# A change to a kernel

A Trainium2 kernel in raw Bass. Each change is traced through the code before it is run; then its result is given, and at the end why.

## The inputs

From the reference program:

~~~python
D_MODEL = 1024
BATCH = 1
SEQ = 256
DEPTH = 2
MEM_LEN = 256
EPS = 1e-6
Q_BLOCK = 128
A_HEADS = 8
A_QK_DIM = 64
A_V_DIM = 2 * A_QK_DIM
A_WIDTH = A_HEADS * A_V_DIM
B_WIDTH = D_MODEL // 2
CONV_W = 3
C_HEADS = 12
C_DIM = 128
C_WIDTH = C_HEADS * C_DIM
X_HEADS = 4
X_DIM = 128
X_WIDTH = X_HEADS * X_DIM
EVEN_MIX = A_WIDTH + B_WIDTH + X_WIDTH
ODD_MIX = C_WIDTH + X_WIDTH
EVEN_IN = 4 * A_WIDTH + 4 * B_WIDTH + 2 * X_WIDTH
ODD_IN = 4 * C_WIDTH + C_HEADS + 2 * X_WIDTH
DEPTH_2 = 1
GRID_W = 64
CTX_LEN = 256
HEAD_DIM = 64
ATTN_HEADS = 8
ATTN_KV_HEADS = 2
GQA_GROUP = ATTN_HEADS // ATTN_KV_HEADS
RET_HEADS = 8
ATTN_WIDTH = ATTN_HEADS * HEAD_DIM
KV_WIDTH = ATTN_KV_HEADS * HEAD_DIM
RET_WIDTH = RET_HEADS * HEAD_DIM
MIX_WIDTH = ATTN_WIDTH + RET_WIDTH
IN_PROJ_WIDTH = ATTN_WIDTH + 2 * KV_WIDTH + 4 * RET_WIDTH
FFN_HIDDEN = -(-8 * D_MODEL // (3 * 256)) * 256
N_MOD = 6
QBLOCK = 128
RET_CHUNK = 128
ROPE_BASE = 10000.0
ATTN_SCALE = HEAD_DIM ** -0.5
def setup_inputs(seed=0):
    out = dict(first_inputs(seed))
    for name, value in second_inputs(seed + 1).items():
        if name != "x":
            out[name + "_2"] = value
    return out
def setup_inputs(seed=0):
    import zlib
    import numpy as np
    out = dict(_drawn_inputs(seed))
    spreads = {}
    factors = {'e_norm_g': 3.112,
     'e_a_q_norm_g': 8.0,
     'e_a_k_norm_g': 8.0,
     'e_a_out_norm_g': 7.789,
     'e_b_conv_b': 8.0,
     'e_x_q_norm_g': 8.0,
     'e_x_k_norm_g': 8.0,
     'e_mem_norm_g': 8.0,
     'o_norm_g': 8.0,
     'o_c_q_norm_g': 8.0,
     'o_c_k_norm_g': 8.0,
     'o_x_q_norm_g': 8.0,
     'o_x_k_norm_g': 8.0,
     'o_mem_norm_g': 8.0,
     'g_post_mix_2': 200.0,
     'g_pre_ffn_2': 86.31,
     'g_post_ffn_2': 190.879,
     'q_norm_g_2': 64.0,
     'k_norm_g_2': 64.0,
     'ctx_2': 3.382,
     'c_ctx_2': 3.86,
     'b_mod_2': 8.0,
     'g_pre_mix_2': 8.0,
     'ret_decay_fwd_2': 8.0,
     'ret_decay_bwd_2': 8.0}
    for name, (base, spread) in spreads.items():
        noise = np.random.default_rng([zlib.crc32(name.encode()), seed]).standard_normal(out[name].shape)
        drawn = base * np.exp(spread * noise) if base else spread * noise
        out[name] = __import__('jax').numpy.asarray(drawn.astype(out[name].dtype))
    for name, factor in factors.items():
        out[name] = (out[name] * factor).astype(out[name].dtype)
    return out
~~~

## The kernel

This version passes the check below. Parts that the changes do not touch are left out, as marked.

~~~python
import math
from contextlib import ExitStack
import numpy as np
import concourse.bass as bass
from concourse import mybir
F32 = mybir.dt.float32
F32R = mybir.dt.float32r
ACT = mybir.ActivationFunctionType
ALU = mybir.AluOpType
AX = mybir.AxisListType
P = 128
D = 1024
T = 256
NT = T // P
KT = D // P
CW = 512
# ... lines 17 to 30 left out
def constants():
# ... lines 32 to 39 left out
    pos = np.arange(T).reshape(NT, P).T.astype(np.float32)
    parts["expo"] = np.concatenate([pos + 1, T - pos, T - 1 - pos, pos], axis=1)
    at, out = 0, []
# ... lines 43 to 46 left out
    first = np.concatenate(out, axis=1)
# ... lines 48 to 57 left out
    return first, ret, np.ascontiguousarray(np.concatenate([cc, ss], axis=1))
# ... lines 59 to 65 left out
        self.kind, self.on, self.free = kind, {}, {}
        self.panel, self.sub, self.h, self.src, self.dst, self.waits = panel, sub, h, src, dst, waits
# ... lines 68 to 70 left out
        self.what, self.after, self.rows, self.chunk, self.u, self.ctx = what, after, rows, chunk, u, ctx
        self.prev, self.mod_read, self.bias_done, self.which, self.mod_sb = prev, mod_read, bias_done, which, mod_sb
        self.v_evac, self.g, self.rope_done, self.qfb, self.prev_o = v_evac, g, rope_done, qfb, prev_o
        self.qkT_sb, self.m_ready, self.am_ready, self.ret_sb = qkT_sb, m_ready, am_ready, ret_sb
        self.gate_ready, self.first, self.sq_ready = gate_ready, first, sq_ready
# ... lines 76 to 78 left out
        self.w, self.col, self.ncols, self.src, self.orient, self.kts = w, col, ncols, src, orient, kts
# ... lines 80 to 82 left out
        self.first, self.last = first, last
        self.pair, self.by_k = None, None
# ... lines 85 to 90 left out
        self.gain, self.rows, self.part, self.base, self.kT_sb = gain, rows, part, base, kT_sb
# ... lines 92 to 94 left out
class Plan:
    def __init__(self):
        self.steps = []
        self.count = {}
# ... lines 99 to 101 left out
        self.src = {}
        self.tile_ready = {}
        self.later = {}
        self.pos = 0
# ... lines 106 to 109 left out
        self.chunks = []
        self.pending = {}
        self.put_off = []
    def tick(self, st, *names):
        for n in names:
            self.count[n] = self.count.get(n, 0) + 1
            st.on[n] = self.count[n]
        if "ms_ready" in names and st.kind != "pv":
            st.ms_before, self.stat_ms = self.stat_ms, st.on["ms_ready"]
    def step(self, kind, **kw):
        st = Step(kind, **kw)
        self.steps.append(st)
        return st
    def uses(self, st, bank, by):
        st.free[bank] = self.busy.get(bank)
        self.busy[bank] = (by, st.on[by])
    def next_acc(self, st, by):
        st.acc = self.acc_uses % 2
# ... lines 128 to 130 left out
    def panel(self, w, col, ncols, src, evac, orient="tok", kts=KT, opened=False, order=None, put_off=False, heads_first=False, **kw):
# ... lines 132 to 156 left out
    def parts(self, pan, first, end):
        subk = PAIRK if pan.orient == "pair" else SUBK
        for k0 in range(first, end, subk):
            nk = min(subk, end - k0)
            first = pan.done == 0
# ... lines 162 to 205 left out
    def at(self, pos, make, rank=0):
        self.later.setdefault(max(pos, self.pos), []).append((rank, len(self.steps), make))
# ... lines 208 to 214 left out
        st = self.step("rows_norm", src=src, dst=dst, waits=waits, both=both, summed=summed)
# ... lines 216 to 223 left out
    def transposed(self, norm, key, scale, bias=None, pos=None, banks=("s0", "s1", "tp", "o")):
# ... lines 225 to 243 left out
        def after(make):
# ... lines 245 to 249 left out
        st = self.step("rows_T0", xn=xn, ready=ready[0])
# ... lines 251 to 269 left out
        a.pair, b.pair = "first", a
# ... lines 271 to 274 left out
        st = self.step("mix_rows", part=t, summed=ends, which=which, mod_sb=mod_sb)
# ... lines 276 to 282 left out
        st = self.step("mix_add", part=rows.part, first=rows)
# ... lines 284 to 286 left out
        st = self.step("row_stat", part=add.part, first=add)
# ... lines 288 to 291 left out
        st = self.step("row_scale", part=stat.part, first=stat)
        self.tick(st, "rows_ready", "rows_act")
        return st
    def head(self, h, pos, gap=4):
# ... lines 296 to 342 left out
        def due(at, make, rank=0):
# ... lines 344 to 352 left out
    def grouped(self, pos, q, lat):
        units = [Unit(n) for n in range(8)]
        def scores(x):
# ... lines 356 to 412 left out
    def residual(self):
        return [(n, self.count[n]) for n in ("resid_done", "post_done") if n in self.count]
    def load(self, what, after=0, rows=0):
        st = self.step("load", what=what, after=after, rows=rows)
        self.tick(st, "loaded_" + what)
        return st
    def mod(self, pos, chunk, ctx=False, gap=2):
        pos = max(pos, self.pos)
# ... lines 421 to 427 stand in the diff
        def out():
# ... lines 429 to 436 stand in the diff
        if chunk in GATE_CHUNKS:
            self.summed[chunk] = done
# ... lines 439 to 444 stand in the diff
            self.tick(st, "gate_ps", "gate_sb")
            self.uses(st, "tp", "gate_sb")
            self.chunks.append(chunk)
        self.at(max(pos, self.pos), rows, 2)
def make_plan(stop=None):
    pl = Plan()
# ... lines 451 to 457 left out
    st = pl.norm_rows("g0", "g0", ("loaded_x0", 16), ("loaded_x1", 16), both=True)
# ... lines 459 to 469 left out
    for chunk in range(4):
# ... lines 471 to 492 left out
    st = pl.step("conv", gate=ev.on["gate_ready"])
    pl.tick(st, "ytmp_ready", "yhi_ready", "y_ready")
    for k in range(8, 12):
        pl.tile_ready[k] = st.on["y_ready"]
# ... lines 497 to 503 left out
    st = pl.norm_rows("h", "gates", both=True, summed=outs)
# ... lines 505 to 507 left out
    pl.tile_ready = {}
    W = "o_w_in"
    pl.panel(W, 6144, 12, "x", "forget", "row")
    def forget_turn():
        st = pl.step("forget_turn")
        pl.tick(st, "forget_ps", "forget_in")
        pl.uses(st, "o", "forget_in")
        pl.step("forget_log")
    pl.at(pl.pos, forget_turn)
    def forget_sum():
        st = pl.step("forget_sum")
# ... lines 519 to 524 stand in the diff
    for chunk in (6, 7, 8, 9, *GATE_CHUNKS[:2]):
        m = pl.mod(m, chunk)
    pl.panel(W, 6668, CW, "x", "gate", "col", tile=12)
# ... lines 528 to 537 stand in the diff
            assert not pl.pending["g2"]
            pl.load("ctx", after=pl.count["o_ps"])
            pl.load("rope", after=pl.count["o_ps"])
# ... lines 541 to 543 left out
        evs.append(pl.panel(W, 3072 + CW * g, CW, "x", "copy", dst=(buf, 2)))
# ... lines 545 to 551 left out
        b = heads("C", buf, evs, b, 4, 4 * g, gap=3 if g == 2 else 4, rows=masked)
        pl.panel(W, 4608 + CW * g, CW, "x", "gate", "col", tile=4 * g)
    assert not pl.pending["g0"]
    pl.load("post_mix", after=pl.count["o_ps"], rows=pl.count["rt_ps"])
    assert m <= pl.pos + 4, (m, pl.pos)
    pl.gate_row(pl.pos + 6, 4)
    pl.gate_row(pl.pos + 9, 5)
    V = "w_in_2"
# ... lines 560 to 569 stand in the diff
    if stop == 2:
        pl.flush()
        pl.step("store")
        return finish(pl)
    pl.load("ret", after=pl.count["o_ps"])
    st = pl.norm_rows("h", "gates", both=True, summed=[o.panel.ev for o in outs])
    pl.step("decays")
    pl.panel(V, 1280, CW, "side", "copy", dst=("g2", 0))
# ... lines 578 to 582 left out
    pl.tile_ready = {}
# ... lines 584 to 586 left out
    def ctx_state():
        st = pl.step("ctx_state", v_evac=v_evac)
# ... lines 589 to 601 left out
    def gqa_kT():
        st = pl.step("gqa_kT", ready=[("rope_done", lat.on["rope_done"])])
# ... lines 604 to 626 left out
    pl.tile_ready = {}
    pl.pair_last()
    rows, add, stat, scaled = {}, {}, {}, {}
    rows[0] = pl.mix_rows(outs, 0, 0, pl.count["gate_sb"])
    add[0] = pl.mix_add(rows[0])
    rows[1] = pl.mix_rows(outs, 1, 0, pl.count["gate_sb"])
# ... lines 633 to 660 left out
def retention(pl, rq, pos):
    ready = [("rope_done", rq[1].on["rope_done"]), ("v_evac", rq[2].on["v_evac"])]
    turned, queries, scores, out = {}, {}, {}, {}
    def ret_q():
        st = pl.step("ret_q", rope_done=pl.count["rope_done"])
# ... lines 666 to 686 left out
        st = pl.step("ret_norm", half=half, ret_sb=pl.count["ret_sb"])
# ... lines 688 to 690 left out
        st = pl.step("ret_out", half=half, gate_ready=pl.gated[4])
# ... lines 692 to 699 left out
        pl.at(pos + n, lambda n=n: beside(n))
        if n % 2 == 0 and n > 0:
            pl.at(pos + n, lambda n=n: ret_norm(n // 2 - 1), 2)
# ... lines 703 to 709 stand in the diff
        if st.kind == "split":
            out.append(st)
            held = [(n - 1, kind, x) for n, kind, x in held]
        rest = []
        for n, kind, x in held:
            needed = st.kind not in PASSABLE and not (st.kind == "rows_norm" and not st.both) \
                or (st.kind in ("PT", "oT") and x.h and x.h is st.h)
# ... lines 717 to 731 left out
        elif st.kind in ("evac_normrope", "conv") or (st.kind == "evac_rope" and not st.panel.put_off) \
# ... lines 733 to 735 left out
def finish(pl):
# ... lines 737 to 744 left out
    for st in pl.steps:
# ... lines 746 to 757 left out
    for st in out:
# ... lines 759 to 767 left out
        elif st.kind == "mod":
            if st.part == 0:
                mod_load = Load(len(raws), "w_mod", st.u * RAWK * P, RAWK, st.chunk * CW, CW, None)
                raws.append(mod_load)
            st.raw = mod_load
            st.raw.read = ("mod_read", st.on["mod_read"])
# ... lines 774 to 780 stand in the diff
forget_sb forget_ps logf_ready logf_e cum_ps cum_sb cum_sb2 cum_out rows_in mask0 mask1
gq_ps gq_sb gs_ps g_max g_exp g_p gPT_ps gPT_sb go_ps
kfb_ready state_ps state_sb kT_ps kT_sb qfb_ready m_arg m_exp m_ready am_ready ret_sb ret_mid rn_ready
post_done t0_done mcol_done cols_ps cols_sb gains_ready lam_in lam_exp tanh_c lg_exp dec_arg dec_exp setup_pool gate_ps gate_sb logf_a
taps_done dve_chain act_chain pool_chain stored""".split()
def program(nc, w, out, stop=None):
    first_c, ret_c, rope_c = constants()
    pl = make_plan(stop)
    ctx = ExitStack()
    with ctx:
        place = [(nc.sbuf_base + 31) // 32 * 32]
        def sb(name, shape, dtype=F32, at=None):
# ... lines 793 to 814 left out
        gates = sb("gates", [P, 16, T])
        h_res = sb("h_res", [P, NT, D])
        pbuf = sb("pbuf", [P, 768])
# ... lines 818 to 823 stand in the diff
        negcum = sb("negcum", [P, 4, T])
# ... lines 825 to 830 stand in the diff
        cst = sb("cst", [P, nfirst])
        rows1, rows2 = macc[:, 0, 0:P], macc[0:9, 0, P:2 * P]
        cols = sb("cols", [P, P + 9])
# ... lines 834 to 837 left out
        modc = sb("modc", [P, 2, 48])
# ... lines 839 to 858 left out
        ident = const("ident")
        ones = const("tri", P, 2 * P)
# ... lines 861 to 867 left out
        kfb = gflat[:, 2048:4096].rearrange("p (t h f d) -> p t h f d", t=NT, h=8, f=2)
# ... lines 869 to 884 left out
        tp = ctx.enter_context(nc.psum_tensor("tp", [P, CW], F32))
        opsum = ctx.enter_context(nc.psum_tensor("opsum", [P, CW], F32))
        S = {n: ctx.enter_context(nc.semaphore(n)) for n in SEMS}
# ... lines 888 to 918 left out
        def _(sp):
            for t in range(NT):
                sp.dma_start(rows_of["g0"][:, t, :], w["x"][0, t * P:(t + 1) * P, :]).then_inc(S[f"loaded_x{t}"], 16)
            for r in pl.raws:
# ... lines 923 to 925 left out
                src = w[r.w][r.row:r.row + r.nk * P, r.col:r.col + r.ncols].rearrange("(k p) n -> p k n", p=P)
# ... lines 927 to 929 left out
            for t in range(NT):
                sp.wait_ge(S[name], pl.count[name] - (t == 0 and name == "post_done"))
# ... lines 932 to 936 left out
        def _(pe):
            mm, tr = nc.tensor.matmul, nc.tensor.transpose
            def wait(pair):
                if pair:
                    pe.wait_ge(S[pair[0]], pair[1])
# ... lines 942 to 961 left out
            def sub(st):
# ... lines 963 to 976 left out
                    tok_tile(s.pair, 1).then_inc(S["sub_done"], 1)
# ... lines 978 to 1002 left out
                last.then_inc(S["sub_done"], 1)
            def setup(st):
                pe.wait_ge(S["loaded_rows"], 16 * 3)
                tr(tp[:, 0:P], rows1, ident)
                mm(tp[:, P:P + 9], rows2, ident[0:9, 0:9], is_transpose=True).then_inc(S["cols_ps"], 1)
            def rows_T(st):
                wait(st.free[st.bank])
                for pair in st.ready:
                    wait(pair)
# ... lines 1012 to 1018 left out
            def rows_T0(st):
                for b in ("s0", "s1", "tp", "o"):
                    wait(st.free[b])
# ... lines 1022 to 1031 left out
            def qkT_(st):
                h = st.h
                wait(st.free["tp"])
                for pair in h.ready:
                    wait(pair)
# ... lines 1037 to 1042 left out
            def scores(st):
                h = st.h
                pe.wait_ge(S["qkT_sb"], st.qkT_sb)
                for b in h.banks:
                    wait(st.free[b])
# ... lines 1048 to 1059 left out
            def PT(st):
                h = st.h
                pe.wait_ge(S["p_ready"], st.p_ready)
                wait(st.free["tp"])
# ... lines 1064 to 1070 left out
            def pv(st):
                h = st.h
                pe.wait_ge(S["PT_sb"], st.PT_sb)
                wait(st.free["o"])
                for pair in h.ready:
                    wait(pair)
# ... lines 1077 to 1085 left out
                else:
                    mm(opsum[:, 0:T], v[:, 0, :], ptb[:, 0:T], start=True, stop=False)
                    last = mm(opsum[:, 0:T], v[:, 1, :], ptb[:, T:2 * T], start=False, stop=True)
                last.then_inc(S["o_ps"], 1)
            def oT(st):
                pe.wait_ge(S["on_ready"], st.on_ready)
                wait(st.free["tp"])
                tr(tp[:, 0:P], ytok[:, 0:P], ident)
                tr(tp[:, P:T], ytok[:, P:T], ident).then_inc(S["oT_ps"], 1)
# ... lines 1095 to 1106 stand in the diff
                mm(tp[:, :], ones, macc[:, st.chunk % 2, :], start=True, stop=True).then_inc(S["gate_ps"], 1)
            def forget_turn(st):
                pe.wait_ge(S["forget_sb"], 1)
                wait(st.free["o"])
                for t in range(NT):
                    last = tr(opsum[:, 12 * t:12 * t + 12], cumT[:, t * P:(t + 1) * P], ident[0:12, 0:12])
                last.then_inc(S["forget_ps"], 1)
            def forget_sum(st):
                pe.wait_ge(S["logf_ready"], st.on["logf_ready"])
                wait(st.free["o"])
# ... lines 1117 to 1123 left out
            def ctx_state(st):
                pe.wait_ge(S["kfb_ready"], 4)
                pe.wait_ge(S["v_evac"], st.v_evac)
                wait(st.free["o"])
# ... lines 1128 to 1133 left out
            def g_q(st):
                for pair in st.ready:
                    wait(pair)
                wait(st.free[("tp", "o")[st.half]])
# ... lines 1138 to 1144 left out
            def g_scores(st):
# ... lines 1146 to 1148 left out
                for b in ("s0", "s1"):
                    wait(st.free[b])
# ... lines 1151 to 1154 left out
            def g_PT(st):
                x = st.h
                pe.wait_ge(S["g_p"], x.norm.on[("g_p0", "g_p")[st.part]])
                wait(st.free["tp"])
# ... lines 1159 to 1161 left out
            def g_pv(st):
                x = st.h
                pe.wait_ge(S["gPT_sb"], st.PT_sb)
                wait(st.free.get("o"))
                for pair in st.ready:
                    wait(pair)
# ... lines 1168 to 1173 left out
            def gqa_kT(st):
                for pair in st.ready:
                    wait(pair)
                wait(st.free["tp"])
# ... lines 1178 to 1180 left out
            def ret_T(st):
                wait(st.free["tp"])
                for pair in st.ready:
                    wait(pair)
                for i in (0, 1):
                    src = grp("g1", i).rearrange("p (t n) -> p t n", t=NT)
# ... lines 1187 to 1189 left out
            def ret_T2(st):
                wait(st.free["tp"])
# ... lines 1192 to 1196 left out
            def ret_scores(st):
                pe.wait_ge(S["qkT_sb"], st.qkT_sb)
                wait(st.free["s0"])
                wait(st.free["s1"])
# ... lines 1201 to 1205 left out
            def ret_pv(st):
                pe.wait_ge(S["am_ready"], st.am_ready)
                pe.wait_ge(S["qkT_sb"], st.qkT_sb)
                wait(st.free["o"])
# ... lines 1210 to 1218 left out
            def ret_out(st):
                pe.wait_ge(S["rn_ready"], st.on["rn_ready"])
                wait(st.free["tp"])
                for k in range(2):
                    for t in range(NT):
                        kk = 2 * st.half + k
# ... lines 1225 to 1231 stand in the diff
            for st in pl.steps:
                if st.kind in does:
                    does[st.kind](st)
        @block.scalar
        def _(act):
# ... lines 1237 to 1239 left out
            act.dma_start(macc[:, 0, 0:P], w["vec_rows"][0:P, :]).then_inc(S["loaded_rows"], 16)
            act.dma_start(cst[:, 0:n_id], w["const_first"][:, 0:n_id]).then_inc(S["loaded_rows"], 16)
            act.dma_start(macc[0:9, 0, P:2 * P], w["vec_rows"][P:P + 9, :]).then_inc(S["loaded_rows"], 16)
# ... lines 1243 to 1245 left out
            def wait(pair):
                if pair and pair[1] > 0:
                    act.wait_ge(S[pair[0]], pair[1])
            def link(ins):
                chain[0] += 1
                ins.then_inc(S["act_chain"], 1)
                act.wait_ge(S["act_chain"], chain[0])
# ... lines 1253 to 1256 left out
            def before_squares(st):
                wait(("ms_ready", st.ms_before))
                wait(st.free["scr"])
# ... lines 1260 to 1265 left out
            def split(st):
                s = st.sub
                raw_wait(act, s.raw)
                if s.i >= SPLIT_SLOTS:
                    act.wait_ge(S["sub_done"], s.i - SPLIT_SLOTS + 1)
                n = s.panel.ncols
                nc.scalar.copy(slab(whi, s.i % SPLIT_SLOTS, 0, s.nk, n),
                               slab(raw, s.raw.i % RAW_SLOTS, s.koff, s.nk, n)).then_inc(S["hi_ready"], 1)
# ... lines 1274 to 1289 left out
            def rows_T(st):
# ... lines 1291 to 1299 left out
                wait(("mcol_done", st.ready_cols))
                b = scale_cols(st.bias)
                tmp = scr[:, st.q % 2 * CW:st.q % 2 * CW + CW].rearrange("p (k t) -> p k t", t=T)
                for dst in (hi, tmp):
                    if dst is tmp:
                        wait(st.free["scr"] if st.q == 0 else ("rt_lo", st.on["rt_lo"] - 2))
# ... lines 1306 to 1310 left out
            def rows_Tk(st):
# ... lines 1312 to 1316 left out
                wait(("mcol_done", st.ready_cols))
                f(hi, x, ACT.Identity, scale=a, bias=b)
                if k == 0:
                    wait(st.free["scr"])
# ... lines 1321 to 1323 left out
            def mix_rows(st):
                for i, x in enumerate(st.summed):
                    if st.part == 0:
                        wait(("t0_done", x.on["t0_done"]))
                        wait(st.free["scr"])
                    else:
                        act.wait_ge(S["sub_done"], x.done)
# ... lines 1331 to 1333 left out
            def row_stat(st):
                wait(("post_done", st.first.on["post_done"]))
                wait(st.free["scr"])
                f(scr[:, :], h_res[:, st.part, :], ACT.Square, accum_out=stat(st, 0)[:, 0:1]).then_inc(S["sq_ready"], 1)
            def row_scale(st):
                wait(("rstd_ready", st.first.on["rstd_ready"]))
                f(rows_of["gates"][:, st.part, CW:D], h_res[:, st.part, CW:D], ACT.Copy, scale=stat(st.first, 2)[:, 0:1])\
                    .then_inc(S["rows_act"], 1)
            def evac_resid(st):
                wait(st.free["scr"])
# ... lines 1344 to 1371 left out
            def conv(st):
# ... lines 1373 to 1379 left out
            def forget_sum(st):
                wait(("cum_sb", 1))
                nc.scalar.mul(cumT, opsum[0:12, 64:64 + T], -1.0).then_inc(S["cum_sb2"], 1)
            def qkT_(st):
# ... lines 1384 to 1388 left out
                f(qkT[:, 1, :], tp[:, T:2 * T], ACT.Copy).then_inc(S["qkT_sb"], 1)
# ... lines 1390 to 1405 left out
            def PT(st):
# ... lines 1407 to 1409 left out
                nc.scalar.copy(ptb[:, 0:n], tp[:, 0:n]).then_inc(S["PT_sb"], 1)
            def pv(st):
# ... lines 1412 to 1419 left out
                else:
                    wait(("ytmp_ready", st.on["ytmp_ready"]))
                    nc.scalar.copy(yhi[:, h.tile, :], ytmp[:, :]).then_inc(S["yhi_ready"], 1)
            def oT(st):
                wait(("ytmp_ready", st.on["ytmp_ready"]))
                nc.scalar.copy(yhi[:, st.h.tile, :], ytmp[:, :]).then_inc(S["yhi_ready"], 1)
# ... lines 1426 to 1431 left out
            def ctx_state(st):
                wait(("state_ps", 1))
                nc.scalar.mul(sfb, opsum[:, :].rearrange("p (h d) -> p h d", h=8), 0.125).then_inc(S["state_sb"], 1)
            def evac_kv(st):
                act.wait_ge(S["sub_done"], st.done)
# ... lines 1437 to 1442 left out
            def g_q(st):
# ... lines 1444 to 1447 left out
            def g_exps(st):
                x = st.h
                wait(("g_max", x.scores.on["g_max"]))
# ... lines 1451 to 1455 left out
            def g_PT(st):
# ... lines 1457 to 1460 left out
            def g_pv(st):
                if st.h.t == 1:
                    wait(("go_ps", st.on["go_ps"]))
                    nc.scalar.copy(yhi[:, st.h.j, :], opsum[:, 0:T]).then_inc(S["yhi_ready"], 1)
            def gqa_kT(st):
                wait(("kT_ps", 1))
                nc.scalar.copy(kT2[:, :], tp[:, :]).then_inc(S["kT_sb"], 1)
            def ret_T(st):
# ... lines 1469 to 1471 left out
                f(qkT[:, 1, :], tp[:, T:2 * T], ACT.Copy).then_inc(S["qkT_sb"], 1)
            def ret_T2(st):
                wait(("qkT_ps", st.on["qkT_ps"]))
                wait(("o_ps", st.prev_o))
                nc.scalar.copy(qfbT, tp[:, :].rearrange("p (a t) -> p a t", t=T)).then_inc(S["qkT_sb"], 1)
            def ret_exp(st):
# ... lines 1478 to 1489 left out
            def ret_out(st):
                wait(("ytmp_ready", st.on["ytmp_ready"]))
                k = 4 + 2 * st.half
                nc.scalar.copy(yhi[:, k:k + 2, :], scr[:, 0:512].rearrange("p (k t) -> p k t", t=T))\
                    .then_inc(S["yhi_ready"], 1)
# ... lines 1495 to 1503 stand in the diff
                f(scr[:, 0:CW], acc2(st.acc)[:, 0, :], ACT.Square, accum_out=mixsq[:, st.c, 0:1])\
                    .then_inc(S["sq_ready"], 1)
# ... lines 1506 to 1512 left out
            def evac_ff(st):
                act.wait_ge(S["sub_done"], st.done)
                if st.kind == "evac_ffa":
                    wait(("gate_ready", st.on["gate_ready"] - 1))
                else:
                    wait(st.free["scr"])
                nc.scalar.copy(half_of(st), acc2(st.acc)[:, :, T:2 * T]).then_inc(S["ff_lo"], 1)
# ... lines 1520 to 1524 left out
            def late_two(st):
                st = st.first
                if st.kind == "evac_ffb":
                    wait(("ytmp_ready", st.on["ytmp_ready"]))
                    nc.scalar.copy(y_part(st.tiles[0], 2, 0), half_of(st)).then_inc(S["yhi_ready"], 1)
            does = {"setup_gains": setup_gains, "split": split, "rows_norm": rows_norm, "rows_T": rows_T, "rows_Tk": rows_Tk,
# ... lines 1531 to 1542 left out
        def _(dve):
            tt, ts, stt = nc.vector.tensor_tensor, nc.vector.tensor_scalar, nc.vector.scalar_tensor_tensor
            chain = [0]
            def wait(pair):
                if pair and pair[1] > 0:
                    dve.wait_ge(S[pair[0]], pair[1])
            def link(ins):
                chain[0] += 1
                ins.then_inc(S["dve_chain"], 1)
                dve.wait_ge(S["dve_chain"], chain[0])
# ... lines 1553 to 1584 left out
            def split(st):
                s, n = st.sub, st.sub.panel.ncols
                dve.wait_ge(S["hi_ready"], s.i + 1)
                slot = s.i % SPLIT_SLOTS
                tt(slab(wlo, slot, 0, s.nk, n), slab(raw, s.raw.i % RAW_SLOTS, s.koff, s.nk, n),
                   slab(whi, slot, 0, s.nk, n).bitcast(F32), ALU.subtract).then_inc(S["lo_ready"], 1)
# ... lines 1591 to 1597 left out
            def rows_norm(st):
# ... lines 1599 to 1606 left out
                dst, src = rows_of[st.dst], rows_of[st.src]
                for c in (slice(0, CW), slice(CW, D)):
                    ts(dst[:, 0, c], src[:, 0, c], stat(st, 2)[:, 0:1], None, ALU.mult).then_inc(S["rows_ready"], 1)
            def rows_norm_late(st):
                wait(("rstd_ready", st.on["rstd_ready"]))
                dst, src = rows_of[st.dst], rows_of[st.src]
# ... lines 1613 to 1649 left out
            def conv_taps(st):
# ... lines 1651 to 1663 left out
            def conv_mul(st):
# ... lines 1665 to 1668 left out
            def conv(st):
# ... lines 1670 to 1684 left out
            def evac_forget(st):
                dve.wait_ge(S["sub_done"], st.done)
                nc.vector.tensor_copy(cumT, acc[0:12, 2 * st.acc, 0:T]).then_inc(S["forget_sb"], 1)
            def forget_turn(st):
# ... lines 1689 to 1695 left out
            def forget_sum(st):
# ... lines 1697 to 1701 left out
            def scores(st):
# ... lines 1703 to 1716 left out
                if h.type == "C":
                    wait(("PT_ps", st.prev_pt))
                    wait(("mask1", h.rows["mask1"]))
# ... lines 1720 to 1751 left out
            def pv(st):
# ... lines 1753 to 1763 left out
            def g_scores(st):
# ... lines 1765 to 1767 left out
            def g_norm(st):
# ... lines 1769 to 1774 left out
            def g_pv(st):
# ... lines 1776 to 1785 left out
            def oT(st):
# ... lines 1787 to 1792 left out
            def mod(st):
                raw_wait(dve, st.raw)
                wait(("mod_read", st.prev))
# ... lines 1796 to 1801 stand in the diff
                    m = macc[:, v if st.ctx else st.chunk % 2, :]
                    if k == 0:
                        ins = ts(m, src, c, None, ALU.mult)
                    else:
                        ins = stt(m, src, c, m, ALU.mult, ALU.add)
                ins.then_inc(S["mod_read"], 1)
            def gate_rows(st):
                c, i = st.chunk, st.chunk >= 6
                at = slice((c % 2) * CW, (c % 2 + 1) * CW)
                dve.wait_ge(S["loaded_post_ffn" if i else "loaded_post_mix"], 16 * 2)
                wait(("gate_ps", st.on["gate_ps"]))
                g, b = post_gain[i][:, at], gate_bias[i][:, at]
# ... lines 1814 to 1822 stand in the diff
                    last = stt(mcol[name][:, :], modc[:, v, at:at + 8], 1.0, cols[:, ROW[g]:ROW[g] + 8],
                               ALU.add, ALU.mult)
                last.then_inc(S["mcol_done"], 1)
                wait(("mcol_done", st.on["mcol_done"]))
            def rope_tables(st):
# ... lines 1828 to 1859 left out
            def evac_rope(st):
                dve.wait_ge(S["sub_done"], st.done)
                wait(st.free["scr"])
# ... lines 1863 to 1906 left out
            def kfb_(st):
                wait(("dec_exp", 1))
                wait(("v_evac", st.v_evac))
                decayed(kfb, grp("g2", 0), 2, st.q // 2, st.q % 2).then_inc(S["kfb_ready"], 1)
# ... lines 1911 to 1916 left out
            def ret_arg(st):
                h = st.h
                dve.wait_ge(S["loaded_ret"], 16)
                wait(("lg_exp", 1))
                dve.wait_ge(S["sub_done"], st.after)
# ... lines 1922 to 1927 left out
            def ret_two(st):
                wait(("m_exp", st.h + 1))
                stt(ret_d[:, st.h, :], ident, 1.0, ret_d[:, st.h, :], ALU.add, ALU.mult).then_inc(S["m_ready"], 1)
# ... lines 1931 to 1960 left out
            def evac_mix(st):
                dve.wait_ge(S["sub_done"], st.done)
                wait(("gate_sb", st.mod_sb))
                c = slice(st.c * CW, (st.c + 1) * CW)
                tt(mixed[:, 1, c], acc2(st.acc)[:, 1, :], post_gain[st.which][:, c], ALU.mult).then_inc(S["v_evac"], 1)
                wait(("sq_ready", st.on["sq_ready"] - 1))
                tt(mixed[:, 0, c], acc2(st.acc)[:, 0, :], post_gain[st.which][:, c], ALU.mult).then_inc(S["v_evac"], 1)
            def mix_rows(st):
                t, n = st.part, len(st.summed)
                wait(("gate_sb", st.mod_sb))
                for i, x in enumerate(st.summed):
# ... lines 1972 to 1978 left out
                    tt(mixed[:, t, c], acc2(x.acc)[:, t, :], post_gain[st.which][:, c], ALU.mult).then_inc(S["v_evac"], 1)
# ... lines 1980 to 1988 left out
            def row_scale(st):
                wait(("rstd_ready", st.first.on["rstd_ready"]))
# ... lines 1991 to 2023 left out
            does = {"setup": setup, "setup_gains": setup_gains, "split": split, "rows_norm": rows_norm,
# ... lines 2025 to 2038 left out
        def _(pool):
            def wait(pair):
                if pair and pair[1] > 0:
                    pool.wait_ge(S[pair[0]], pair[1])
            groups_of = {"rows_norm": NT, "evac_norm": 16, "evac_normrope": 16, "evac_ctxkv": 4, "evac_latkv": 4,
                         "pv": NT, "ret_norm": 8, "mix_rows": 1, "row_stat": 1}
            def rstd(st):
                n = 1024 // st.gs if st.kind == "evac_norm" else groups_of[st.kind]
                i = 3 * (st.on["rstd_ready"] % 3)
                ms, to = (pv_stat[:, i, :] for i in (1, 2)) if st.kind == "pv" else (small[:, i + k, 0:n] for k in (1, 2))
                wait(("ms_ready", st.on["ms_ready"]))
                nc.gpsimd.tensor_tensor(to, ms, half_neg[:, 0:n], ALU.pow).then_inc(S["rstd_ready"], 1)
            def forget_sum(st):
                wait(("cum_sb2", 1))
                pool.dma_start(scratch, cumT).then_inc(S["cum_out"], 16)
# ... lines 2054 to 2059 stand in the diff
                for dst, src, name in ((negcum0[:, :, :], negcum[:, :, 0:P], "mask0"),
# ... lines 2061 to 2066 stand in the diff
                    .then_inc(S["loaded_h"], 16)
            def load(st):
                wait(("o_ps", st.after))
                wait(("rt_ps", st.rows))
# ... lines 2071 to 2081 left out
                else:
                    i = st.what == "post_ffn"
                    pool.dma_start(post_gain[i], w["g_post_ffn_2" if i else "g_post_mix_2"].to_broadcast([P, D]))\
                        .then_inc(s, 16)
                    row = ROW["b_mod"] + (40 if i else 16)
                    pool.dma_start(gate_bias[i].rearrange("p (r n) -> p r n", n=P),
# ... lines 2088 to 2094 stand in the diff
                if st.kind in groups_of and "rstd_ready" in st.on:
                    rstd(st)
_INS = ["x", "mem", "e_norm_g", "e_w_in", "e_w_out", "e_a_q_norm_g", "e_a_k_norm_g", "e_a_lambda",
# ... lines 2098 to 2128 left out
    named.update(const_first=first_c, const_ret=ret_c, const_rope=rope_c)
# ... lines 2130 to 2138 left out
~~~

## The check

Each version is built for the chip and then run in the instruction-level simulator with its race detector on. The run must end, and the outputs must be finite and agree with the reference within bounds. A version can fail by a data race, a semaphore race, a deadlock, NaN or inf, wrong values, a read of memory that it has not written, or a refusal by the build. The simulator fills memory that was never written with NaN and refuses most reads of bytes that still belong to an earlier tile.

## Change 1, to the kernel above

~~~diff
--- before.py
+++ after.py
@@ -421,7 +421,7 @@
         stride = 2 if ctx else 1
         def read(k):
             st = self.step("mod", chunk=chunk, u=k // RAWK, part=k % RAWK, ctx=ctx, prev=self.count.get("mod_read", 0),
-                           after=self.count.get("mod_ps", 0))
+                           after=self.count.get("mod_ps", 0), rows=self.count.get("mod_row", 0))
             self.tick(st, "mod_read")
             done.append(st.on["mod_read"])
         done = []
@@ -429,8 +429,13 @@
             st = self.step("mod_out", chunk=chunk, ctx=ctx, mod_read=done[-1])
             self.tick(st, "mod_ps", "mod_sb")
             self.uses(st, "tp", "mod_sb")
+            st.rows = self.count.get("mod_row", 0)
+            self.at(self.pos + 1, lambda: self.step("mod_take", first=st), -2)
+            self.at(self.pos + 2, lambda: rows(st))
+        def rows(out):
+            st = self.step("mod_row", first=out)
+            self.tick(st, "mod_row", "mod_row")
             self.chunks.append(chunk)
-            self.at(self.pos + 1, lambda: self.step("mod_take", first=st), -2)
         last = pos + (KT - 1) * stride
         for k in range(KT):
             self.at(pos + k * stride, lambda k=k: read(k), 3)
@@ -439,6 +444,14 @@
         else:
             self.at(last + gap, out, 2)
         return last + (max(4, gap + 1) if ctx else 1)
+    def mod_turn(self, pos, which, chunks):
+        def turn():
+            assert set(chunks) <= set(self.chunks)
+            st = self.step("mod_turn", which=which, rows=self.count["mod_row"])
+            self.tick(st, "turn_ps", "mcol_done")
+            self.uses(st, "tp", "mcol_done")
+            self.at(self.pos + 1, lambda: self.step("mod_cols", which=which, first=st), -2)
+        self.at(max(pos, self.pos), turn, 2)
     def gate_row(self, pos, chunk):
         def rows():
             st = self.step("gate_rows", chunk=chunk, mod_read=self.summed[chunk][KT - 1])
@@ -519,6 +532,7 @@
         pl.tick(st, "logf_ready", "cum_ps", "cum_sb", "cum_sb2", "cum_out")
         pl.uses(st, "o", "cum_sb2")
     pl.at(pl.pos + 2, forget_sum)
+    pl.mod_turn(pl.pos + 3, "mix", range(4))
     evs.append(pl.panel(W, 6156, CW, "x", "norm", gs=128, dst=("g1", 0)))
     b = heads("X", "g1", evs, pl.pos, 4, 12, gain="ox")
     m = max(m, pl.pos + 4)
@@ -528,10 +542,6 @@
     def context():
         st = pl.norm_rows("g2", "g2", ("loaded_ctx", 16))
         pl.transposed(st, "side", "ctx_A", "ctx_B", pos=[pl.pos + n for n in (3, 4, 6, 7)], banks=("s0", "o", "s0", "s1"))
-    def mix_cols():
-        assert set(range(4)) <= set(pl.chunks)
-        pl.tick(pl.step("mod_cols", which="mix", mod_sb=pl.count["mod_sb"]), "mcol_done")
-    pl.at(pl.pos + 1, mix_cols, 3)
     for g in range(3):
         buf = ("g2", "g0", "g1")[g]
         if g == 2:
@@ -560,10 +570,7 @@
     pl.panel(V, 512, 256, "side", "ctxkv")
     outs = [pl.panel("o_w_out", c * CW, CW, "y", "resid", kts=ODD_Y // P, c=c, opened=True) for c in range(2)]
     pl.at(pl.pos + 9, lambda: pl.step("rope_tables"))
-    def ffn_cols():
-        assert set(range(4, 10)) <= set(pl.chunks)
-        pl.tick(pl.step("mod_cols", which="ffn", mod_sb=pl.count["mod_sb"]), "mcol_done")
-    pl.at(pl.pos + 11, ffn_cols)
+    pl.mod_turn(pl.pos + 11, "ffn", range(6, 10))
     for c, a, e in ((0, 12, 16), (0, 0, 8), (1, 12, 16), (0, 8, 12), (1, 0, 12)):
         pl.parts(outs[c].panel, a, e)
     assert not any(pl.pending.values())
@@ -703,7 +710,7 @@
     pl.at(pos + 4, lambda: ret_out(0), 3)
     return lambda: ret_out(1)
 PASSABLE = ("sub", "split", "rows_T", "evac_norm", "evac_copy", "evac_gate", "evac_conv_h", "evac_conv_c", "evac_conv_b",
-            "evac_conv_z", "qkT", "scores", "PT", "pv", "oT", "forget_rows", "mod", "mod_out", "mod_take", "gate_rows", "load", "g_q", "gqa_kT", "g_scores", "g_exps", "g_norm", "g_PT", "g_pv", "ret_arg", "ret_exp", "ret_two", "kfb", "forget_turn", "rope_tables", "mod_cols", "conv_taps", "conv_mul", "conv", "evac_ffa", "evac_ffb")
+            "evac_conv_z", "qkT", "scores", "PT", "pv", "oT", "forget_rows", "mod", "mod_out", "mod_take", "mod_row", "mod_turn", "gate_rows", "load", "g_q", "gqa_kT", "g_scores", "g_exps", "g_norm", "g_PT", "g_pv", "ret_arg", "ret_exp", "ret_two", "kfb", "forget_turn", "rope_tables", "mod_cols", "conv_taps", "conv_mul", "conv", "evac_ffa", "evac_ffb")
 def late_halves(steps):
     out, held = [], []
     for st in steps:
@@ -774,7 +781,7 @@
     pl.steps, pl.raws = out, raws
     return pl
 SEMS = """raw_loaded0 raw_loaded1 raw_loaded2 raw_loaded3 raw_loaded4 raw_loaded5 loaded_rows loaded_first loaded_x0 loaded_x1 loaded_h loaded_x loaded_ctx loaded_rope
-loaded_ret loaded_post_mix loaded_post_ffn hi_ready lo_ready sub_done mod_read mod_ps mod_sb
+loaded_ret loaded_post_mix loaded_post_ffn hi_ready lo_ready sub_done mod_read mod_ps mod_sb mod_row turn_ps
 sq_ready ms_ready rstd_ready rows_ready rows_act rt_ps rt_hi rt_lo qk_evac v_evac tanh_ready gate_ready
 conv_u ff_lo ff_sum resid_done forget_in rope_done norm_mid ytmp_ready yhi_ready y_ready
 qkT_ps qkT_sb s_ps s_rd mx_ready exp_ready p_ready PT_ps PT_sb o_ps on_ready oT_ps
@@ -818,6 +825,7 @@
         ptb = sb("ptb", [P, 512])
         qkT = sb("qkT", [P, 2, T])
         ytmp = sb("ytmp", [P, T])
+        ffn_row = pbuf[0:16, 512:640]
         scr = sb("scr", [P, 1024])
         macc = sb("macc", [P, 2, CW])
         nc_at = place[0]
@@ -825,6 +833,7 @@
         negcum0 = sb("negcum0", [P, 4, P])
         rett = sb("rett", [P, 4, P], at=nc_at)
         ret_d = sb("ret_d", [P, 8, P], at=nc_at + 4 * P * 4)
+        mix_row, mix_st = negcum[0:32, 2, 0:P], negcum0[:, :, :].rearrange("p a n -> p (a n)")
         ytok = sb("ytok", [P, T], at=nc_at)
         pv_sq = sb("pv_sq", [P, T], at=nc_at + T * 4)
         nfirst = first_c.shape[1]
@@ -1095,12 +1104,16 @@
             def mod_out(st):
                 pe.wait_ge(S["mod_read"], st.mod_read)
                 wait(st.free["tp"])
-                for v in range(2 if st.ctx else 1):
-                    src = macc[:, v if st.ctx else st.chunk % 2, :]
-                    for i in range(4):
-                        last = mm(tp[:, v * 4 + i:v * 4 + i + 1], src[:, i * P:(i + 1) * P], ones[:, 0:1],
-                                  start=True, stop=True)
+                for i in range(2):
+                    src = macc[:, i, :] if st.ctx else macc[:, st.chunk % 2, i * T:(i + 1) * T]
+                    last = mm(tp[i * 64:i * 64 + 64, 0:CW if st.ctx else T], ones[:, 0:64], src, start=True, stop=True)
                 last.then_inc(S["mod_ps"], 1)
+            def mod_turn(st):
+                pe.wait_ge(S["mod_row"], 16 * st.rows)
+                wait(st.free["tp"])
+                rows = mix_row if st.which == "mix" else ffn_row
+                n = rows.shape[0]
+                tr(tp[:, 0:n], rows, ident[0:n, 0:n]).then_inc(S["turn_ps"], 1)
             def gate_rows(st):
                 pe.wait_ge(S["mod_read"], st.mod_read)
                 wait(st.free["tp"])
@@ -1225,7 +1238,7 @@
                         last = tr(tp[:, k * T + t * P:k * T + (t + 1) * P], ret[:, t, kk * P:(kk + 1) * P], ident)
                 last.then_inc(S["rt_ps"], 1)
             does = {"sub": sub, "setup": setup, "rows_T": rows_T, "rows_T0": rows_T0, "rows_T1": rows_T1, "qkT": qkT_, "scores": scores, "PT": PT, "pv": pv,
-                    "oT": oT, "mod_out": mod_out, "gate_rows": gate_rows, "forget_turn": forget_turn, "forget_sum": forget_sum, "ctx_state": ctx_state,
+                    "oT": oT, "mod_out": mod_out, "mod_turn": mod_turn, "gate_rows": gate_rows, "forget_turn": forget_turn, "forget_sum": forget_sum, "ctx_state": ctx_state,
                     "gqa_kT": gqa_kT, "g_q": g_q, "g_scores": g_scores, "g_PT": g_PT, "g_pv": g_pv,
                     "ret_T": ret_T, "ret_T2": ret_T2, "ret_scores": ret_scores, "ret_pv": ret_pv,
                     "ret_out": ret_out}
@@ -1495,9 +1508,11 @@
             def mod_take(st):
                 st = st.first
                 wait(("mod_ps", st.on["mod_ps"]))
-                n = 2 if st.ctx else 1
-                nc.scalar.copy(modc[:, 0:n, 4 * st.chunk:4 * st.chunk + 4],
-                               tp[:, 0:4 * n].rearrange("p (v i) -> p v i", v=n)).then_inc(S["mod_sb"], 1)
+                if st.ctx:
+                    wait(("mod_row", 16 * st.rows))
+                    nc.scalar.copy(mix_st, tp[:, :]).then_inc(S["mod_sb"], 1)
+                else:
+                    nc.scalar.copy(macc[:, st.chunk % 2, 0:T], tp[:, 0:T]).then_inc(S["mod_sb"], 1)
             def evac_mix(st):
                 act.wait_ge(S["sub_done"], st.done)
                 wait(st.free["scr"])
@@ -1796,6 +1811,7 @@
                 k = RAWK * st.u + st.part
                 if k == 0:
                     wait(("mod_ps", st.after))
+                    wait(("mod_row", 16 * st.rows))
                 src = raw[:, st.raw.i % RAW_SLOTS, st.part, :]
                 for v in range(2 if st.ctx else 1):
                     c = scol[:, 8 * v + k:8 * v + k + 1]
@@ -1814,9 +1830,10 @@
                 link(tt(b, tp[:, :], b, ALU.add))
                 tt(g, b, g, ALU.mult).then_inc(S["gate_sb"], 1)
             def mod_cols(st):
-                wait(("mod_sb", st.mod_sb))
                 n, a, b = (2, 0, 16) if st.which == "mix" else (1, 24, 40)
-                link(tt(modc[:, 0:n, a:b], modc[:, 0:n, a:b],
+                st = st.first
+                wait(("turn_ps", st.on["turn_ps"]))
+                link(tt(modc[:, 0:n, a:b], tp[:, 0:16 * n].rearrange("p (v i) -> p v i", v=n),
                         cols[:, ROW["b_mod"] + a:ROW["b_mod"] + b].unsqueeze(1).to_broadcast([P, n, b - a]), ALU.add))
                 for name, v, at, g in ((("mix_A", 0, 8, "pre_mix"), ("ctx_A", 1, 8, "pre_mix"))
                                        if st.which == "mix" else (("ffn_A", 0, 32, "pre_ffn"),)):
@@ -2054,6 +2071,7 @@
             def forget_rows(st):
                 wait(("s_rd", st.prev))
                 wait(("cum_out", 16))
+                wait(("mcol_done", 1))
                 pool.dma_start(negcum[:, :, :], scratch[4 * st.g:4 * st.g + 4, :].unsqueeze(0).to_broadcast([P, 4, T]))\
                     .then_inc(S["rows_in"], 16)
                 wait(("rows_in", 16 * st.on["rows_in"]))
@@ -2061,6 +2079,16 @@
                                        (negcum[:, :, P:T], negcum[:, :, P:T], "mask1")):
                     nc.gpsimd.affine_select(out=dst, in_=src, pattern=[[0, 4], [-1, P]], compare_op=ALU.is_ge,
                                             fill=BIG, base=0, channel_multiplier=1).then_inc(S[name], 1)
+            def mod_row(st):
+                st = st.first
+                wait(("mod_sb", st.on["mod_sb"]))
+                for i in range(2):
+                    if st.ctx:
+                        src, r, dst = mix_st[64 * i:64 * i + 1, :], 16 * i + 4 * st.chunk, mix_row
+                    else:
+                        src, r, dst = macc[64 * i:64 * i + 1, st.chunk % 2, 0:T], 4 * (st.chunk - 6) + 2 * i, ffn_row
+                    n = src.shape[1] // P
+                    pool.dma_start(dst[r:r + n, :], src.rearrange("o (i n) -> o i n", n=P)).then_inc(S["mod_row"], 16)
             def load_mem(st):
                 pool.wait_ge(S["raw_loaded1"], 16)
                 pool.dma_start(h_res[:, :, :], w["mem"].rearrange("b (t p) d -> p (b t) d", p=P))\
@@ -2088,7 +2116,7 @@
                                    w["vec_rows"][row:row + 8, :].unsqueeze(0).to_broadcast([P, 8, P])).then_inc(s, 16)
             nc.gpsimd.memset(half_neg[:, :], -0.5).then_inc(S["setup_pool"], 1)
             pool.wait_ge(S["setup_pool"], 1)
-            does = {"load_mem": load_mem, "forget_sum": forget_sum, "forget_rows": forget_rows, "load": load}
+            does = {"load_mem": load_mem, "mod_row": mod_row, "forget_sum": forget_sum, "forget_rows": forget_rows, "load": load}
             for st in pl.steps:
                 if st.kind in does:
                     does[st.kind](st)
~~~

### Trace

1. The diff, in order.
- `mod` read: each step records `rows`, the `mod_row` count at its creation.
- `out`: schedules `mod_take` one position later and `mod_row` two later. `mod_row` ticks its count twice, for two DMAs.
- `mod_turn` (new): a PE transpose in `tp`, counted by `turn_ps`, with DVE `mod_cols` one position later. It replaces `mix_cols` and `ffn_cols`.
- `PASSABLE` and `SEMS`: new names.
- Memory: `ffn_row = pbuf[0:16, 512:640]`, `mix_row = negcum[0:32, 2, 0:P]`, `mix_st` = all of `negcum0`.
- PE `mod_out`: two matmuls with 64 ones columns, into partitions 0-63 and 64-127 of `tp`.
- ACT `mod_take`: copies to `mix_st` (ctx) or `macc[:, chunk % 2, 0:T]`.
- DVE `mod` waits on `mod_row` at k == 0. `mod_cols` reads `tp`.
- Pool: `forget_rows` waits `mcol_done` 1. `mod_row` issues two DMAs, each +16.

2. Is the new matmul legal? The output is 64 partitions starting at 0 or 64, up to 512 fp32 columns, which is one bank. K is 128, and each matmul starts its own group. The second `start=True` covers other quadrants, and nothing accumulates. `ones` is the constant block `gate_rows` already uses. Legal. For ctx, half i holds vector i, 512 wide. Otherwise half i holds columns 256i to 256i+255.

3. Do the rows land correctly? ctx: `16 * i + 4 * st.chunk` with n = 4. Chunk 0 fills rows 0-3 and 16-19, chunk 3 fills 12-15 and 28-31, so all 32 rows are written. ffn: `4 * (chunk - 6) + 2 * i` with n = 2. Chunk 6 fills 0-3 and chunk 9 fills 12-15, so all 16 are written. The transposes give `tp[:, 0:32]` and `tp[:, 0:16]`. `mod_cols` views these as (v i) with i = 16, matching `modc` 0:16 and 24:40. Values agree.

4. DMA shapes: the destination is [4, 128] or [2, 128] and the source [1, 4, 128] or [1, 2, 128]. Element counts match, 512 and 256. The source stays in one partition and the destination steps partitions in dim 0, which the chip's rule allows. No printed line shows whether the builder objects to a leading 1.

5. Do `mix_row` and `mix_st` collide with aliases? `negcum` is 4096 B from `nc_at`. `ytok` takes 0-1023 and `pv_sq` 1024-2047. `mix_row` takes 2048-2559 and `mix_st` 4096-6143. No overlap with the head buffers. `rett` and `ret_d` belong to retention, loaded later. `forget_rows` overwrites `negcum` only after `wait(("mcol_done", 1))`, which follows the transpose and all ctx DMAs. Closed. The uses of `pbuf` columns 512 and up are left out.

6. Does the `mcol_done` wait make a cycle? It needs DVE `mod_cols`, PE `mod_turn` and eight Pool DMAs. The assertion `set(chunks) <= set(self.chunks)` puts those `mod_row` steps before the turn. The order of `forget_rows` against them is left out. In `mod_cols`, after `st = st.first`, the turn step carries both `on["turn_ps"]` and `on["mcol_done"]`, so the names resolve.

7. ctx buffer reuse. `mix_st` is refilled only after `wait(("mod_row", 16 * st.rows))` on ACT. `mod_row` comes two positions after `out`, rank 0. The next chunk starts no earlier than last+4, its reads at rank 3. So chunk 1 waits for 32, chunk 2 for 64, chunk 3 for 96, and no later row DMA is issued until the wait is met. `mod_turn` waits 128, and PE runs it before chunk 6's `mod_out`: the turn is at pos+3, the chunk 6 reads start at a later pos+4 or beyond. Ordered.

8. Non-ctx buffer reuse: is every `mod_row` target tied to one set of increments? Stride is 1. Let chunk 6's last read be at L. Its `out` is at L+2, take at L+3, row at L+4. Chunk 7 starts at L+1, when the count is 8, so it waits 128, already reached. Chunk 7 ends at L+8, with `out` at L+10 and row at L+12. Chunk 8 reads first at L+9 with count 10, so DVE waits 160 before rewriting `macc` slot 0. Chunk 6's DMAs take the semaphore 128 to 160.

9. Can chunk 7's DMAs be in flight at that wait? PE `mod_out(7)` waits only `mod_read` and `tp`. That `mod_read` is incremented by DVE before the chunk 8 wait. ACT `mod_take(7)` waits only `mod_ps`, as its `mod_row` wait stands under `if st.ctx`. Pool waits only `mod_sb`, then issues two more +16 DMAs. None of these waits for 160. The name `mod_row` is new, and all its waits are printed: DVE at k == 0, ACT for ctx, PE in `mod_turn`. So by these waits chunk 7's increments are unordered with both chunk 6's increments and the DVE wait.

10. Does the queue close it? Both pairs come from Pool. The Trainium skill's DMA page says that completion is not ordered between DMAs, and that two in flight on one semaphore let the later one's early engine completions fill an earlier count. By these waits alone, the wait for 160 can therefore pass with part of chunk 6 outstanding. DVE would then rewrite `macc[:, 0, :]` while a DMA still reads row 0 or row 64 of it. Timing makes this unlikely, some eight positions apart, but none of these waits orders it.

11. Other trips. Chunk 9 waits 192 with chunk 8's DMAs possibly in flight. Chunk 4 waits 224, and by the waits of step 9 alone chunk 9's could be in flight. Same pattern. Chunk 5 waits 256, everything issued, and `mod_turn("ffn")` waits 256 as well. Those are unambiguous.

12. PSUM: `mod_turn` registers `tp` as freed by `mcol_done`, and DVE reads `tp` before that increment. `mod_take` reads before `mod_sb`. No bank conflict appears.

13. Weighing: values and ctx ordering hold. The first structural fault is likely the DVE wait of 160 on `mod_row`, which by the waits of step 9 either chunk 6's or chunk 7's DMA increments can meet. The kernel gives the overlapping raw and `x` row loads separate semaphores (`raw_loaded0` to `raw_loaded5`, `loaded_x0`, `loaded_x1`). The `macc` overlap follows only from that wait passing early. The forecast is a semaphore race. The remaining doubt is whether the detector judges by ordering or by the observed timing, under which the run would pass.

Verdict before the run: it fails with a semaphore race (chance of passing: 40 in 100).

### Result

The version failed with a semaphore race.

~~~text
SemaphoreRace: Pool (I-11145) increments semaphore 123:mod_row from 192 to 208 and is not ordered after DVE (I-9887)'s wait for it >= 192, which can be met by Pool (I-11140) (incremented it to 176), Pool (I-11141) (incremented it to 192) and also by Pool (I-11141) (incremented it to 192) and this update: on hardware the wait may pass after either.
~~~

## Trying a fix

Step 11 found it, as its chunk 9 case: DVE (I-9887) waits for 192, Pool (I-11140) and (I-11141) are chunk 7's DMAs, and the 192 to 208 update is chunk 8's first. Pool must issue each `mod_row` pair after the previous pair's full count, which also protects every other wait.

~~~diff
--- before.py
+++ after.py
@@ -2081,4 +2081,5 @@
                                             fill=BIG, base=0, channel_multiplier=1).then_inc(S[name], 1)
             def mod_row(st):
+                wait(("mod_row", 16 * (st.on["mod_row"] - 2)))
                 st = st.first
                 wait(("mod_sb", st.on["mod_sb"]))
~~~

`on["mod_row"] - 2` is the count before the step's own two ticks, so chunk 8 waits for 192 on Pool before its DMAs. Its updates then follow all that DVE's wait counts, and the same holds at 128, 160 and 224. Only DMAs already issued are awaited, so no cycle arises. The risk is a second fault that the first one hid: left-out uses of `pbuf` from column 512 or of `negcum0`, or the builder's view of the leading 1 in the source. Chance of passing: 77 in 100.

The patched version passed the check.

The run confirms that ordering each `mod_row` pair behind the previous pair's full count removes the reported race; the patched version was not run on a chip. The patch cures the fault. It gives up the overlap between successive pairs, and holds Pool's queue until the previous pair has landed. Taking ACT's `mod_row` wait in `mod_take` out of `if st.ctx` would also order it, by the printed lines; that was not run. No left-out use of `pbuf` or `negcum0` failed in the simulator.

## Why change 1 failed

An increment that a wait did not count is safe if it is ordered after the wait or after the increments that the wait counted; here it was neither. The Trainium skill's DMA page gives the reason: a DMA's engines finish independently, so a later DMA in flight can fill an earlier one's count.

Before the change no DMA read `macc` in this chain. PE's `mod_ps` alone guarded its reuse.

A chip could be harmed: DVE may overwrite slot 1 while chunk 7's DMA still reads it, which puts wrong values into `ffn_row`.

The trace in hindsight. The forecast was right. Step 9 decided it, by finding that Pool issues further increments without waiting for the earlier ones, and step 10 gave the page's rule. Step 11 named the reported pair exactly.

Steps 9 and 13 put the fault first at the wait for 160, with chunk 7's increments "unordered" against it. The report is for a later wait and names one pair only, not the earlier pair. A wait outside those of step 9 may order it; lines that would show this are left out, so that claim was a guess.

The result settles step 13's doubt about the detector: it judges by ordering. The patched version settles that the builder accepts the leading-1 source shape; that its data and the `pbuf` columns are right is shown in the simulator only.

To carry over. When a change puts several DMAs on one semaphore, take each wait's value and check every DMA that the wait does not count. It must be issued either after that wait has passed or after the DMAs that the wait counts have landed; one of the two is enough. If neither holds, order its issue behind the earlier DMAs or give each slot its own semaphore.
